# A change to a kernel

A Trainium2 kernel in Tile for eight cores. Each change is traced through the code before it is run; then its result is given, and at the end why.

## The inputs

From the reference program:

~~~python
D_MODEL = 1024
BATCH = 1
SEQ = 512
DEPTH = 2
CHUNK = 64
MEM_LEN = 256
POOL_GROUPS = 4
POOL_WINDOWS = (2, 4, 8, 16)
POOL_WIDTH = D_MODEL // 2
POOL_GC = POOL_WIDTH // POOL_GROUPS
N_HEADS = 8
HEAD_DIM = 64
ATTN_WIDTH = N_HEADS * HEAD_DIM
IDX_HEADS = 8
IDX_DIM = 64
TOPK_MAX = 256
Q_BLOCK = 128
ATTN_SCALE = HEAD_DIM ** -0.5
IDX_W_SCALE = (IDX_DIM ** -0.5) * (IDX_HEADS ** -0.5)
MEM_HEADS = 4
MEM_HEAD_DIM = 128
MEM_WIDTH = MEM_HEADS * MEM_HEAD_DIM
MEM_SCALE = MEM_HEAD_DIM ** -0.5
N_BRANCH = 3
REL_BUCKETS = 32
REL_MAX_DIST = 1024
EPS = 1e-6
NEG = -1e30
IN_SPLITS = (POOL_WIDTH, POOL_WIDTH,
             ATTN_WIDTH, ATTN_WIDTH, ATTN_WIDTH, ATTN_WIDTH,
             IDX_HEADS * IDX_DIM, IDX_DIM, IDX_HEADS,
             MEM_WIDTH, MEM_WIDTH,
             N_BRANCH * D_MODEL)
IN_COLS = sum(IN_SPLITS)
kernel_name = "hybrid_pool_dsa_mem_gated_trunk"
_drawn_inputs = setup_float32
def setup_float32(seed: int = 0) -> dict:
    key = jax.random.key(0)
    ks = jax.random.split(key, 14)
    f32 = jnp.float32
    nrm = lambda k, shape, scale: jax.random.normal(k, shape, f32) * scale
    return {
        "x": nrm(ks[0], (BATCH, SEQ, D_MODEL), 1.0),
        "mem": nrm(ks[1], (BATCH, MEM_LEN, D_MODEL), 1.0),
        "norm_g": 1.0 + nrm(ks[2], (DEPTH, D_MODEL), 0.02),
        "w_in": nrm(ks[3], (DEPTH, D_MODEL, IN_COLS), D_MODEL ** -0.5),
        "pool_w": nrm(ks[4], (DEPTH, POOL_GROUPS, POOL_GC, POOL_GC), POOL_GC ** -0.5),
        "pool_scale": 1.0 + nrm(ks[5], (DEPTH, POOL_WIDTH), 0.02),
        "mem_norm_g": 1.0 + nrm(ks[6], (DEPTH, D_MODEL), 0.02),
        "w_mem_kv": nrm(ks[7], (DEPTH, D_MODEL, 2 * MEM_WIDTH), D_MODEL ** -0.5),
        "w_branch": nrm(ks[8], (DEPTH, N_BRANCH, POOL_WIDTH, D_MODEL), POOL_WIDTH ** -0.5),
        "w_out": nrm(ks[9], (DEPTH, D_MODEL, D_MODEL), D_MODEL ** -0.5),
        "rel_bias": nrm(ks[10], (REL_BUCKETS, N_HEADS), 0.5),
        "final_g": 1.0 + nrm(ks[11], (D_MODEL,), 0.02),
    }
def setup_float32(seed=0):
    import zlib
    import numpy as np
    out = dict(_drawn_inputs(seed))
    spreads = {}
    factors = {'norm_g': 3.569, 'pool_scale': 6.372, 'mem_norm_g': 8.0, 'final_g': 2.829}
    for name, (base, spread) in spreads.items():
        noise = np.random.default_rng([zlib.crc32(name.encode()), seed]).standard_normal(out[name].shape)
        drawn = base * np.exp(spread * noise) if base else spread * noise
        out[name] = __import__('jax').numpy.asarray(drawn.astype(out[name].dtype))
    for name, factor in factors.items():
        out[name] = (out[name] * factor).astype(out[name].dtype)
    return out
def setup_inputs():
    return {k: jnp.asarray(v).astype(jnp.bfloat16) for k, v in setup_float32(0).items()}
~~~

## The kernel

This version passes the check below. Parts that the changes do not touch are left out, as marked.

~~~python
import math
from contextlib import ExitStack
import ml_dtypes
import numpy as np
import concourse.bass as bass
from concourse import mybir
from concourse.kernels.custom_comms.operand import DstId, remote_transfer
from concourse.libnrt import (
    TRN2_NUM_CORES_PER_NODE,
    PhysicalAddress,
    get_dma_mask_from_physical,
    logical_to_physical_core_id,
# ... lines 13 to 15 left out
AX = mybir.AxisListType
BF = mybir.dt.bfloat16
FH = mybir.dt.float16
F32 = mybir.dt.float32
ALL = ("core_a", "core_b", "hbm")
WINDOWS = (2, 4, 8, 16)
EPS = 1e-6
NEG = -1e30
# ... lines 24 to 30 stand in the diff
        "x": (None, ALL, None),
    }
def _rel_bucket(rel):
    half, max_exact = 16, 8
    n = np.abs(rel)
    nf = np.maximum(n, 1).astype(np.float32)
    large = max_exact + (
        np.log(nf / np.float32(max_exact)) / np.float32(math.log(1024 / max_exact)) * np.float32(half - max_exact)
# ... lines 39 to 41 left out
def _constants():
# ... lines 43 to 48 left out
    for c in range(8):
# ... lines 50 to 53 left out
        src = np.arange(64 + HALO)[:, None] - HALO
# ... lines 55 to 65 left out
def kernel(tc, ins, outs):
    nc = tc.nc
    pe, dve, act, pool, sp = nc.tensor, nc.vector, nc.scalar, nc.gpsimd, nc.sync
    x, mem, w_in = ins["x"], ins["mem"], ins["w_in"]
    out = outs[0]
    onehot_c, admidx_c, bands_c, ident_c = [nc.inline_tensor(a, n) for a, n in zip(
        _constants(), ["c_onehot", "c_admidx", "c_bands", "c_ident"])]
    tscr = nc.dram_tensor("t_scratch", [8, 576], BF)
    sync = mybir.DependencyInfo(mybir.DependencyClass.Sync, mybir.DependencyReason.DATA)
# ... lines 75 to 81 stand in the diff
        pl = es.enter_context(tc.psum_pool(name="pl", bufs=4))
        pm = es.enter_context(tc.psum_pool(name="pm", bufs=4))
        def mm_ps(shape, dt=F32):
            return pm.tile(shape, dt, name="mm", tag="mm")
        s8 = lambda ap: ap.rearrange("p (s f) -> p s f", s=8)
        L2 = range(2)
        loads = []
        def ld(dst, src, eng=sp, after=None):
            i = eng.dma_start(out=dst, in_=src)
            size = mybir.dt.size(dst.dtype) * math.prod(dst.shape)
            out_bytes = size
            for earlier, earlier_size in reversed(loads):
                out_bytes += earlier_size
                if out_bytes > WINDOW:
                    tc.add_manual_dep(i.ins, earlier.ins.name, sync, reason="bounded queue of loads")
                    break
            if after is not None:
                tc.add_manual_dep(i.ins, after.ins.name, sync, reason="load gives way")
            loads.append((i, size))
# ... lines 101 to 104 left out
        act.preload_act_table(AF.Exp)
        ident, rev, dupm = cbf[:, 0:128], cbf[:, 128:256], cbf[:, 256:512]
        grow = cst.tile([8, 128], BF, name="grow")
        sp.dma_start(out=grow[:], in_=ins["norm_g"][0, :].rearrange("(k p) -> k p", p=128))
        grow2 = cst.tile([32, 128], BF, name="grow2")
        zb = cst.tile([128, 512], BF, name="zb")
        dve.memset(zb[:], 0.0)
        ones = cst.tile([128, 128], F32, name="ones")
        dve.memset(ones[:], 1.0)
        mhalf = cst.tile([128, 2], F32, name="mhalf")
        dve.memset(mhalf[:], -0.5)
        eps = cst.tile([128, 1], F32, name="eps")
        dve.memset(eps[:], EPS)
        mean1 = cst.tile([128, 128], BF, name="mean1")
        dve.memset(mean1[:], 1.0 / 1024)
# ... lines 120 to 135 stand in the diff
            kw = dict(rearrange=pat) if a2a else dict(repeat=pat)
            n = cc.remote_dma_broadcast_einops(dst, src, remote_sem=s, **kw)
            cc.wait_inc(s, n, acquire=[dst])
        W = [dict() for _ in L2]
        def load_w(l, name, cols, c0, src=w_in, after=None, pieces=slice(None)):
            if name not in W[l]:
                W[l][name] = w1.tile([128, 8, cols], BF, name=f"w_{name}", tag=f"w_{name}")
            t = W[l][name]
            src = src[l, :, bass.ds(c0, cols)].rearrange("(k p) c -> p k c", p=128)
            n = 2 if cols == 128 else 4
            for i in list(range(n))[pieces]:
                r = slice(8 // n * i, 8 // n * (i + 1))
                ld(t[:, r], src[:, r], after=after)
# ... lines 149 to 158 stand in the diff
            for i in range(2):
                ld(t[:, 4 * i:4 * i + 4], src[:, 4 * i:4 * i + 4])
            W[0]["mkv"] = t
        def load_idx(l):
            t = w1.tile([128, 8, 584], BF, name="w_idx", tag="w_idx")
            src = w_in[l, :, C_IQ:C_IQ + 584].rearrange("(k p) c -> p k c", p=128)
            ld(t[:, :, 512:584], src[:, :, 512:584])
# ... lines 166 to 180 stand in the diff
            for i in range(8):
                ld(t[:, i], src[:, i])
            W[l]["out"] = t
        load_idx(0)
        pid = sp.partition_id()
        cfh = cst.tile([128, 512], FH, name="cfh")
        ident_h, i2, ident_half, i2_half, blk = cfh[:, 0:128], cfh[:, 128:192], cfh[:, 192:320], cfh[:, 320:384], cfh[:, 384:512]
# ... lines 188 to 194 stand in the diff
        sp.dma_start(out=grow2[24:32, :], in_=ins["pool_scale"][:, :].rearrange("l (g p) -> (l g) p", p=128))
        mem_sb = wk.tile([128, 2, 1024], BF, name="mem_sb", tag="gt")
        relb = cst.tile([32, 8], BF, name="relb")
        oh = cst.tile([32, 576], BF, name="oh")
        band = cst.tile([64 + HALO, 4, 64], FH, name="band")
        pw = cst.tile([128, 8, 128], BF, name="pw")
        swap32 = cst.tile([128, 128], F32, name="swap32")
# ... lines 202 to 226 stand in the diff
        ssq = cst.tile([64, 2], F32, name="ssq")
        g32 = cst.tile([128, 5, 8], F32, name="g32")
        ident32 = cst.tile([128, 128], F32, name="ident32")
        i64f = ident32[0:64, 0:64]
        iqbd = cst.tile([128, 4, 128], FH, name="iqbd")
        qbd = cst.tile([128, 4, 128], FH, name="qbd")
        lin_st = cst.tile([128, 8, 3, 80], FH, name="lin_st")
        pool.memset(iqbd[:], 0.0)
        pool.tensor_copy(ident32[:], ident)
        def warm(n, ps=None):
            if ps is None:
                ps = mm_ps([128, 512])
            for _ in range(n):
                pe.matmul(ps[:], zb[:, 0:128], zb[:], start=True, stop=True)
        wps = pl.tile([128, 512], F32, name="warm", tag="lg")
        warm(5, wps)
        xps = [pm.tile([128, 4, 64], BF, name=f"xps{j}", tag="mm") for j in range(2)]
        for k in range(8):
            pe.transpose(xps[k // 4][:, k % 4, :], x_sb[:, 128 * k:128 * k + 128], ident[0:64, 0:64])
        gps = pm.tile([128, 40], BF, name="gps", tag="mm")
# ... lines 247 to 268 left out
        mrs = cst.tile([128, 2], F32, name="mrs")
        mdg = cst.tile([128, 2, 128], FH, name="mdg")
        def mem_stats():
            for b in range(2):
                junk = wk.tile([128, 1024], BF, name="junk", tag="tmp" if b else "acc")
                if b:
                    act.activation(junk[:], mem_sb[:, b, :], AF.Square, accum_out=mrs[:, b:b + 1])
                else:
                    dve.tensor_tensor_reduce(junk[:], mem_sb[:, b, :], mem_sb[:, b, :], 1.0, 0.0, ALU.mult, ALU.add, mrs[:, b:b + 1])
            pool.tensor_scalar(mrs[:], mrs[:], 1.0 / 1024, EPS, ALU.mult, ALU.add)
            pool.tensor_tensor(mrs[:], mrs[:], mhalf[:], op=ALU.pow)
        def mem_diag():
# ... lines 281 to 287 stand in the diff
                    pe.matmul(ps[:, i, 128 * b:128 * b + 128], mem_sb[:, b, 128 * k:128 * k + 128], mdg[:, b, :], start=True, stop=True)
            return ps
        def mem_gain(k2, ps):
            for i in range(2):
                k = 2 * k2 + i
                if k2 % 2 == 0:
                    act.mul(memg(k), ps[:, i, :], g32[:, 3, k:k + 1])
                else:
                    dve.tensor_scalar(memg(k), ps[:, i, :], g32[:, 3, k:k + 1], None, ALU.mult)
        def mem_kv():
            ps = mm_ps([128, 2, 256])
            for i in range(2):
# ... lines 300 to 308 stand in the diff
            for h in range(4):
                for mb in range(2):
                    pe.transpose(ps[:, h, mb, :], mkv[l][:, 4 + h, 128 * mb:128 * mb + 128], ident_h)
            act.copy(mvT[:, 0:2], ps[:, 0:2])
            act.copy(mvT[:, 2:4], ps[:, 2:4])
        def setup_bias():
            tps = mm_ps([8, 512])
            tps2 = mm_ps([8, 64])
            pe.matmul(tps[:], relb[:], oh[:, 0:512], start=True, stop=True)
            pe.matmul(tps2[:], relb[:], oh[:, 512:576], start=True, stop=True)
            act.copy(tsb[:, 0:512], tps[:])
            act.copy(tsb[:, 512:576], tps2[:])
        ms = tm.tile([64, 1], F32, name="ms")
        dve.scalar_tensor_tensor(ms[:], ssq[:, 0:1], 1024 * EPS, ssq[:, 1:2], ALU.add, ALU.add)
# ... lines 323 to 333 left out
        for k in range(4):
            dve.tensor_scalar(xg[:, k], xps[0][:, k], g32[:, 0, k:k + 1], None, ALU.mult)
            act.mul(xg[:, 4 + k], xps[1][:, k], g32[:, 0, 4 + k:5 + k])
        h = scaled(bc)
        for l in L2:
            w = W[l]
            wi = w["idx"]
            ikp = mm_ps([128, 64])
            for hf in range(2):
                for k in range(8):
                    pe.matmul(ikp[64 * hf:64 * hf + 64, :], wi[:, k, 512:576], h[:, k, :], start=k == 0, stop=k == 7, tile_position=(0, 64 * hf))
            ik_own = wk.tile([128, 64], FH, name="ik_own")
            ik_done = act.copy(ik_own[:], ikp[:])
            send(ik_all[l][:], ik_own[:], pat="R p f -> S p R f")
            send(h_all[l][:], h[:], pat="R p k f -> S p R k f")
# ... lines 349 to 359 stand in the diff
                for hf in range(2):
                    c = slice(64 * hf, 64 * hf + 64)
                    pool.tensor_copy(rev[:, c], ident[:, c][:, ::-1])
                    pool.tensor_copy(swap32[:, c], ident[:, 64 - 64 * hf:128 - 64 * hf])
                    pool.tensor_copy(dupm[:, 128 * hf:128 * hf + 128].rearrange("p (a f) -> p a f", a=2), ident[:, c].unsqueeze(1).broadcast_to([128, 2, 64]))
                    pool.memset(blk[c, 64 - 64 * hf:128 - 64 * hf], 0.0)
                    pool.memset(blk[c, c], 1.0)
# ... lines 367 to 369 left out
            for j in range(2):
                iqp = mm_ps([128, 2, 64])
# ... lines 372 to 392 left out
            R = wk.tile([128, 4, 512], FH, name="R", tag="R")
            sps = mm_ps([128, 256])
            for t in range(4):
                sp_ = pl.tile([128, 512], F32, name="lg", tag="lg")
# ... lines 397 to 410 left out
            S = wk.tile([128, 256], F32, name="S")
            dve.tensor_tensor(S[:], sps[:], am[:], op=ALU.add)
            top = wk.tile([128, 128], F32, name="top")
            state = [S, 0]
            def tk(n):
                for _ in range(n):
                    cur, r = state
                    if r == 16:
                        return
                    dve.max(top[:, 8 * r:8 * r + 8], cur[:])
                    if r < 15:
                        nxt = wk.tile([128, 256], F32, name=f"cur{r % 2}")
# ... lines 423 to 478 stand in the diff
                pe.transpose(vps[:, t, :], lin[l][:, F_V + t, HALO:], ident_h)
# ... lines 480 to 486 stand in the diff
            u = wk.tile([64 + HALO, 4, 128], FH, name="u")
            act.copy(u[:], utp[:])
# ... lines 489 to 596 stand in the diff
                Ps[t] = Pall[:, t]
# ... lines 598 to 604 stand in the diff
            def sums(j):
                ri = tm.tile([128, 2], F32, name="ri")
                dve.reciprocal(ri[:], sm[:, 2 * j:2 * j + 2])
                ir = tm.tile([128, 2, 64], FH, name="ir")
                pool.tensor_tensor(ir[:], i2_half.unsqueeze(1).broadcast_to([128, 2, 64]), ri[:].unsqueeze(2).broadcast_to([128, 2, 64]), op=ALU.mult)
                return ir
            def spread_sums(ir):
                bz = pl.tile([128, 2, 64], F32, name="bz", tag="lg")
                pe.matmul(bz[:], blk, ir[:], start=True, stop=True)
                return bz
            def zscale(j, bz):
                dve.tensor_tensor(zr[:, 2 * j:2 * j + 2], zs[:, 2 * j:2 * j + 2], bz[:], op=ALU.mult)
            def values(t, yps):
                for hf in range(2):
                    for e in range(4):
                        pe.matmul(yps[64 * hf:64 * hf + 64, t % 2, :], v_all[l][:, 2 * e, 128 * t + 64 * hf:128 * t + 64 * hf + 64], PTs[t][:, e, 64 * hf:64 * hf + 64], start=e == 0, stop=e == 3, tile_position=(0, 64 * hf))
            def gated(j, yps):
# ... lines 622 to 654 stand in the diff
            values(2, y23)
            ps = mm_ps([128, 8, 64])
            def branch1(ks):
# ... lines 658 to 686 stand in the diff
                for op, (c0, n) in zip(ops, parts):
                    for oc in range(n):
                        for k in range(4 * kh, 4 * kh + 4):
                            c = 128 * (c0 + oc)
                            pe.matmul(op[:, oc, :], w["out"][:, k, c:c + 128], mg[:, k, :], start=k + oc == 0, stop=k + oc == 6 + n)
            for op, (c0, n) in zip(ops, parts):
                r = slice(c0, c0 + n)
                dve.scalar_tensor_tensor(xT[:, r], op[:], 0.5, xT[:, r], ALU.mult, ALU.add)
                act.activation(sq[:, r], xT[:, r], AF.Square)
                gain(1 if l == 0 else 2, r)
            if l == 0:
                msb = mm_ps([128, 64])
                for k in range(8):
                    pe.matmul(msb[:], mean1[:], sq[:, k, :], start=k == 0, stop=k == 7)
                warm(2)
                h = scaled(rsq(msb[:]))
            else:
                ms = mm_ps([128, 1])
                for hf in range(2):
# ... lines 706 to 712 stand in the diff
                for j in range(2):
                    pe.transpose(ps[64 * j:64 * j + 64, k, :], xg[:, 4 * j + 2 * i + k, :], ident32[:], tile_position=(0, 64 * j))
            if i == 0:
                act.mul(orow[:, 0:256], ps[:].rearrange("p k f -> p (k f)"), rs[:])
            else:
                dve.tensor_scalar(orow[:, 256:512], ps[:].rearrange("p k f -> p (k f)"), rs[:], None, ALU.mult)
        arrived = [sems.pop(0), sems.pop(0)]
        for arm in tc.SwitchCoreId([mybir.EngineType.Pool], n=4 * TRN2_NUM_CORES_PER_NODE):
# ... lines 721 to 725 left out
            cc.remote_dma_fused([remote_transfer(
                dst_ids=[DstId(rid=home.rid, pnc=home.pnc)], dma_engine_mask=masks[rank],
                remote_sem=arrived[rank // 4].sem, src=orow[:], dst=o_half[rank // 4][:, rank % 4, :])])
            if rank == 0:
                for j in range(2):
                    cc.wait_inc(arrived[j], sum(bin(m).count("1") for m in masks[4 * j:4 * j + 4]), acquire=[o_half[j][:]])
# ... lines 732 to 735 left out
~~~

## The check

Each version is built for the chip and then run in the instruction-level simulator with its race detector on. The run must end, and the outputs must be finite and agree with the reference within bounds. A version can fail by a data race, a semaphore race, a deadlock, NaN or inf, wrong values, a read of memory that it has not written, or a refusal by the build. The simulator fills memory that was never written with NaN and refuses most reads of bytes that still belong to an earlier tile. Tile gives a tile its slot at its first write; tiles of one tag take their slots in the order in which the code first writes them, while other ready work may be reordered; a deadlock over slots is found when the kernel is built. The race detector takes semaphore waits and drains, with what follows from them, as order. Queue order serves between TensorE's matmuls and transposes, except in the row-tile case below; on another engine it does not order a compute instruction's write after an earlier compute instruction's read, whatever the distance. It also counts as data races, when nothing orders them, two engines on one PSUM bank and 32-partition quadrant, reads included; two matmuls from different row tiles of one tiling mode into one bank and quadrant; and two Pool instructions in which different Q7 cores both read or both write the same 16 partitions, the cores being counted from each operand's start partition. A wait on an engine's compute instruction covers its earlier compute instructions. Most reads of SBUF or PSUM bytes last written under another tensor's name are refused, padding included.

## Change 1, to the kernel above

~~~diff
--- before.py
+++ after.py
@@ -24,7 +24,7 @@
 C_IQ, C_MQZ, C_G = 3072, 3656, 4680
 F_PU, F_PZ, F_Q, F_K, F_V, F_Z = 0, 4, 8, 12, 16, 20
 HALO = 16
-WINDOW = 1200 * 1024
+WINDOW = 800 * 1024
 GROUPS = [list(range(8))]
 def input_shard_spec():
     return {
@@ -75,7 +75,6 @@
     with ExitStack() as es:
         es.enter_context(tc.manual_schedule())
         cst = es.enter_context(tc.sbuf_pool(name="cst", bufs=1))
-        wp = es.enter_context(tc.sbuf_pool(name="wp", bufs=3))
         w1 = es.enter_context(tc.sbuf_pool(name="w1", bufs=1))
         wk = es.enter_context(tc.sbuf_pool(name="wk", bufs=1))
         tm = es.enter_context(tc.sbuf_pool(name="tm", bufs=2))
@@ -120,16 +119,17 @@
         ik_all = [cst.tile([128, 8, 64], FH, name=f"ik_all{l}") for l in L2]
         h_all = [cst.tile([128, 8, 8, 64], FH, name=f"h_all{l}") for l in L2]
         lin = [cst.tile([128, 24, 80], FH, name=f"lin{l}") for l in L2]
-        mqz = [cst.tile([128, 8, 64], FH, name=f"mqz{l}") for l in L2]
+        mqg = [cst.tile([128, 16, 64], FH, name=f"mqg{l}") for l in L2]
+        y_in = [cst.tile([128, 8, 4, 64], FH, name=f"y_in{l}") for l in L2]
+        parts2 = [cst.tile([128, 16, 64], FH, name=f"parts2{l}") for l in L2]
         mkv_all = cst.tile([128, 8, 2, 256], FH, name="mkv_all")
         mkv = [mkv_all[:, 4 * l:4 * l + 4].rearrange("p r i f -> p (r i) f") for l in L2]
         k_all = [cst.tile([128, 8, 4, 64], FH, name=f"k_all{l}") for l in L2]
         v_all = [cst.tile([128, 8, 512], FH, name=f"v_all{l}") for l in L2]
-        g_all = [cst.tile([128, 8, 3, 64], FH, name=f"g_all{l}") for l in L2]
         o_half = [cst.tile([128, 4, 512], BF, name=f"o_half{j}") for j in range(2)]
-        shared = [t[:] for l in L2 for t in (ik_all[l], h_all[l], lin[l], mqz[l], k_all[l], g_all[l])]
+        shared = [t[:] for l in L2 for t in (ik_all[l], h_all[l], lin[l], mqg[l], k_all[l], y_in[l], parts2[l])]
         shared += [v_all[l][0:64] for l in L2] + [o_half[0][:], o_half[1][:], mkv_all[:]]
-        cc = es.enter_context(tc.collective(replica_groups=GROUPS, shared_outs=shared, sems=17))
+        cc = es.enter_context(tc.collective(replica_groups=GROUPS, shared_outs=shared, sems=19))
         sems = list(cc.sems)
         def send(dst, src, a2a=False, pat=None):
             s = sems.pop(0)
@@ -149,10 +149,10 @@
                 after = None
         def load_lin(l, **kw):
             load_w(l, "lin", 384, pid * 384, **kw)
-        def load_mqz(l, after=None):
-            load_w(l, "mqz", 128, pid * 128 + C_MQZ, after=after)
-        def load_g(l):
-            load_w(l, "g", 384, pid * 384 + C_G)
+        def load_a(l, **kw):
+            load_w(l, "a", 256, pid * 256 + pid // 4 * 1024 + C_MQZ, **kw)
+        def load_b(l):
+            load_w(l, "b", 256, pid // 4 * 2048 + pid % 4 * 256 + C_G)
         def load_mkv():
             t = w1.tile([128, 8, 256], BF, name="w_mkv", tag="w_mkv")
             src = ins["w_mem_kv"][bass.ds(pid // 4, 1), :, bass.ds(pid % 4 * 256, 256)].rearrange("l (k p) c -> p (l k) c", p=128)
@@ -166,15 +166,16 @@
             for i in range(4):
                 ld(t[:, 2 * i:2 * i + 2, 0:512], src[:, 2 * i:2 * i + 2, 0:512], eng=act if l == 0 and i == 0 else sp)
             W[l]["idx"] = t
-        def load_br(l, bs, after=None, free=0):
-            for b in bs:
-                t = wp.tile([128, 4, 1024], BF, name=f"w_br{b}", tag="w_br")
-                src = ins["w_branch"][l, b, :, :].rearrange("(k p) c -> p k c", p=128)
-                for i in range(4):
-                    ld(t[:, i], src[:, i], after=None if i < free else after)
-                    if i >= free:
-                        after = None
-                W[l][f"br{b}"] = t
+        def load_br(l):
+            t = w1.tile([128, 4, 256], BF, name="w_br", tag="w_br")
+            ld(t[:], ins["w_branch"][l, bass.ds(pid // 4 * 2, 1), :, bass.ds(pid % 4 * 256, 256)].rearrange("b (k p) c -> p (b k) c", p=128))
+            W[l]["br"] = t
+        def load_br1(l):
+            t = w1.tile([128, 4, 1024], BF, name="w_br1", tag="w_br1")
+            src = ins["w_branch"][l, 1, :, :].rearrange("(k p) c -> p k c", p=128)
+            for i in range(4):
+                ld(t[:, i], src[:, i])
+            W[l]["br1"] = t
         def load_out(l):
             t = w1.tile([128, 8, 1024], BF, name="w_out", tag="w_out")
             src = ins["w_out"][l, :, :].rearrange("(k p) c -> p k c", p=128)
@@ -188,7 +189,7 @@
         am = cst.tile([128, 256], F32, name="am")
         amr = cst.tile([2, 384], F32, name="amr")
         ld(amr[:], admidx_c[bass.ds(pid, 1), :, :].rearrange("a h c -> (a h) c"))
-        load_lin(0, pieces=slice(0, 2))
+        load_a(0)
         sp.dma_start(out=grow2[0:8, :], in_=ins["norm_g"][1, :].rearrange("(k p) -> k p", p=128))
         sp.dma_start(out=grow2[8:16, :], in_=ins["final_g"][:].rearrange("(k p) -> k p", p=128))
         sp.dma_start(out=grow2[16:24, :], in_=ins["mem_norm_g"][bass.ds(pid // 4, 1), :].rearrange("l (k p) -> (l k) p", p=128))
@@ -202,25 +203,28 @@
         def load_pw(l):
             ld(pw[:, 4 * l:4 * l + 4], ins["pool_w"][l, :, :, :].rearrange("g p c -> p g c"))
         def load_rest():
-            load_lin(0, pieces=slice(2, 4), after=ik_done)
+            load_lin(0, after=ik_done)
             for b in range(2):
                 ld(mem_sb[:, b], mem[0, 128 * b:128 * b + 128, :])
             ld(relb[:], ins["rel_bias"][:, :])
             ld(oh[:], onehot_c[bass.ds(pid, 1), :, :].rearrange("a p c -> (a p) c"))
-            load_mqz(0)
             load_mkv()
-            load_g(0)
+            load_b(0)
             ld(band[:], bands_c[bass.ds(pid, 1), :, :, :].rearrange("a p b c -> (a p) b c"))
             load_pw(0)
         tsb = cst.tile([8, 576], BF, name="tsb")
         bias = cst.tile([128, 4, 512], BF, name="bias")
         def load_bias():
             ld(tscr[:, :], tsb[:])
-            load_br(0, (0,))
+            load_br(0)
             for t in range(4):
                 for h2 in range(2):
                     src = bass.AP(tscr, (2 * t + h2) * 576, [[1, 64], [1, 512]])
                     ld(bias[64 * h2:64 * h2 + 64, t, :], src)
+            load_br1(0)
+            load_out(0)
+            load_idx(1)
+            load_a(1)
         xT = cst.tile([128, 8, 64], F32, name="xT")
         xg = wk.tile([128, 8, 64], F32, name="xg")
         sq = wk.tile([128, 8, 64], BF, name="sq")
@@ -281,7 +285,7 @@
             for b in range(2):
                 dve.tensor_scalar(mdg[:, b, :], ident_h, mrs[:, b:b + 1], None, ALU.mult)
         def mem_turn(k2):
-            ps = mm_ps([128, 2, 256])
+            ps = pl.tile([128, 2, 256], F32, name="mt", tag="lg")
             for i in range(2):
                 for b in range(2):
                     k = 2 * k2 + i
@@ -300,9 +304,8 @@
                 for k in range(8):
                     pe.matmul(ps[:, i, :], W[0]["mkv"][:, k, 128 * i:128 * i + 128], memg(k), start=k == 0, stop=k == 7)
             own = wk.tile([128, 2, 256], FH, name="mkv_own")
-            done = act.copy(own[:], ps[:])
+            act.copy(own[:], ps[:])
             send(mkv_all[:], own[:], pat="R p i f -> S p R i f")
-            return done
         mvT = wk.tile([128, 4, 2, 128], FH, name="mvT")
         def mem_v(l):
             ps = pm.tile([128, 4, 2, 128], FH, name="mvp", tag="mm")
@@ -349,11 +352,12 @@
             if l == 0:
                 load_rest()
             else:
-                load_lin(1, pieces=slice(2, 4), after=ik_done)
-                load_mqz(1)
-                load_g(1)
+                load_lin(1, after=ik_done)
+                load_b(1)
                 load_pw(1)
-                load_br(1, (0, 2, 1))
+                load_br(1)
+                load_br1(1)
+                load_out(1)
             if l == 0:
                 for j in range(2):
                     act.copy(xT[:, 4 * j:4 * j + 4], xps[j][:])
@@ -423,56 +427,113 @@
                         dve.match_replace(nxt[:], top[:, 8 * r:8 * r + 8], cur[:], -3e38)
                         cur = nxt
                     state[:] = [cur, r + 1]
-            lps = [mm_ps([128, 512]) for _ in range(3)]
+            def proj(name, i):
+                ps = mm_ps([128, 512])
+                for k in range(8):
+                    pe.matmul(ps[:], w[name][:, k, 128 * i:128 * i + 128], h_all[l][:, :, k, :], start=k == 0, stop=k == 7)
+                return ps
+            mq_st = wk.tile([128, 8, 2, 64], FH, name="mq_st")
+            for i in range(2):
+                act.copy(mq_st[:, :, i, :], s8(proj("a", i)[:]))
+            send(mqg[l][:].rearrange("p (r i) f -> p r i f", i=2), mq_st[:], a2a=True, pat="R p S i f -> S p R i f")
+            if l == 0:
+                tk(7)
+                mem_stats()
+                tk(2)
+                mem_diag()
+                tk(1)
             for i in range(3):
-                for k in range(4):
-                    pe.matmul(lps[i][:], w["lin"][:, k, 128 * i:128 * i + 128], h_all[l][:, :, k, :], start=k == 0, stop=False)
-            if l == 0:
-                tk(1)
-                mem_stats()
-            for i in range(3):
-                ps = lps[i]
-                for k in range(4, 8):
-                    pe.matmul(ps[:], w["lin"][:, k, 128 * i:128 * i + 128], h_all[l][:, :, k, :], start=False, stop=k == 7)
+                ps = proj("lin", i)
                 act.copy(lin_st[:, :, i, HALO:], s8(ps[:]))
                 act.copy(lin_st[:, 1:8, i, 0:HALO], s8(ps[:])[:, 0:7, 64 - HALO:])
                 if l == 0 and i == 0:
-                    tk(2)
-                    mem_diag()
+                    pe.transpose(gps[:, 8:40], grow2[:], ident[0:32, 0:32])
+                    act.copy(g32[:, 1:5], gps[:, 8:40].rearrange("p (a k) -> p a k", a=4))
+                    setup_bias()
+                    load_bias()
+                if l == 0 and i == 1:
+                    for k2 in range(4):
+                        mem_gain(k2, mem_turn(k2))
             send(lin[l][:].rearrange("p (r i) f -> p r i f", i=3), lin_st[:], a2a=True, pat="R p S i f -> S p R i f")
             if l == 0:
-                pe.transpose(gps[:, 8:40], grow2[:], ident[0:32, 0:32])
-                act.copy(g32[:, 1:5], gps[:, 8:40].rearrange("p (a k) -> p a k", a=4))
-                setup_bias()
-                load_bias()
-                tk(1)
-                mts = [mem_turn(0), mem_turn(1)]
-                mem_gain(0, mts[0])
-                tk(1)
-                mem_gain(1, mts[1])
-                tk(1)
-            ps = mm_ps([128, 512])
-            for k in range(8):
-                pe.matmul(ps[:], w["mqz"][:, k, :], h_all[l][:, :, k, :], start=k == 0, stop=k == 7)
-            mqz_st = wk.tile([128, 512], FH, name="mqz_st")
-            act.copy(mqz_st[:], ps[:])
-            send(mqz[l][:], s8(mqz_st[:]), a2a=True, pat="R p S f -> S p R f")
-            if l == 0:
-                mts = [mem_turn(2), mem_turn(3)]
-                mem_gain(2, mts[0])
-                mem_gain(3, mts[1])
-                tk(1)
-            gt = wk.tile([128, 8, 3, 64], FH, name="gt", tag="gt")
-            def gates(i):
-                ps = mm_ps([128, 512])
-                for k in range(8):
-                    pe.matmul(ps[:], w["g"][:, k, 128 * i:128 * i + 128], h_all[l][:, :, k, :], start=k == 0, stop=k == 7)
-                act.activation(gt[:, :, i, :], s8(ps[:]), AF.Tanh, scale=0.5)
+                mem_kv()
+            tk(16)
+            tps = mm_ps([128, 128])
+            pe.matmul(tps[:], swap32[:], top[:, ::-1], start=True, stop=True)
+            tb = tm.tile([128, 128], F32, name="tb")
+            thr = tm.tile([128, 1], F32, name="thr")
+            dve.scalar_tensor_tensor(tb[:], top[:], 0.5 * NEG, tps[:], ALU.max, ALU.max)
+            dve.tensor_reduce(thr[:], tb[:], axis=AX.X, op=ALU.min)
+            M = wk.tile([128, 256], BF, name="M")
+            dve.tensor_scalar(M[:], S[:], thr[:], NEG, ALU.is_lt, ALU.mult)
             def own_tile(f):
                 return lin[l][:, f:f + 4, HALO:]
+            def tanh(src, nm="th"):
+                th = tm.tile([128, 4, 64], F32, name="th") if nm == "th" else wk.tile([128, 8, 64], FH, name=nm)
+                act.activation(th[:], src, AF.Tanh, scale=0.5)
+                return th
+            def silu2(th, src, nm):
+                o = wk.tile([128, 4, 64], F32, name=nm)
+                dve.scalar_tensor_tensor(o[:], th[:], 1.0, src, ALU.add, ALU.mult)
+                return o
+            gB = wk.tile([128, 2, 512], FH, name="gB")
+            def gates(i):
+                act.activation(gB[:, i, :], proj("b", i)[:], AF.Tanh, scale=0.5)
+            def mem_logits():
+                mlg = mm_ps([128, 2, 256])
+                for t in range(2):
+                    for hf in range(2):
+                        pe.matmul(mlg[64 * hf:64 * hf + 64, t, :], mqg[l][:, 2 * t + hf, :], mkv[l][:, 2 * t + hf, :], start=True, stop=True, tile_position=(0, 64 * hf))
+                nmx = tm.tile([128, 2], F32, name="nmx")
+                dve.tensor_reduce(nmx[:], mlg[:], axis=AX.X, op=ALU.max, negate=True)
+                nms = tm.tile([128, 2], F32, name="nms")
+                dve.tensor_scalar(nms[:], nmx[:], 128 ** -0.5, None, ALU.mult)
+                mP = wk.tile([128, 2, 256], FH, name="mP")
+                msum = tm.tile([128, 2], F32, name="msum")
+                for t in range(2):
+                    act.activation(mP[:, t, :], mlg[:, t, :], AF.Exp, bias=nms[:, t:t + 1], scale=128 ** -0.5, accum_out=msum[:, t:t + 1])
+                mri = tm.tile([128, 2], F32, name="mri")
+                dve.reciprocal(mri[:], msum[:])
+                mdiag = wk.tile([128, 2, 128], FH, name="mdiag")
+                for t in range(2):
+                    dve.tensor_scalar(mdiag[:, t, :], ident_half, mri[:, t:t + 1], None, ALU.mult)
+                return mP, mdiag
+            def mem_weights(mP, mdiag):
+                mpt = mm_ps([128, 2, 2, 128])
+                for t in range(2):
+                    for mb in range(2):
+                        pe.matmul(mpt[:, t, mb, :], mP[:, t, 128 * mb:128 * mb + 128], mdiag[:, t, :], start=True, stop=True)
+                mPT = wk.tile([128, 2, 2, 128], FH, name="mPT")
+                act.copy(mPT[:], mpt[:])
+                return mPT
+            y2 = wk.tile([128, 2, 4, 4, 64], FH, name="y2", tag="gt")
+            def spread_y(b):
+                dve.tensor_copy(y2[:, b, 1:4], y2[:, b, 0:1].broadcast_to([128, 3, 4, 64]))
+            def mem_values(mPT):
+                myp = mm_ps([128, 4, 64])
+                for hd in range(4):
+                    for mb in range(2):
+                        pe.matmul(myp[:, hd, :], mvT[:, hd, mb, :], mPT[:, hd // 2, mb, 64 * (hd % 2):64 * (hd % 2) + 64], start=mb == 0, stop=mb == 1)
+                dve.tensor_tensor(y2[:, 1, 0], myp[:], mzs[:], op=ALU.mult)
+                spread_y(1)
+            def pooled():
+                pps = mm_ps([128, 4, 64])
+                for g in range(4):
+                    pe.matmul(pps[:, g, :], u[:, g, :], band[:, g, :], start=True, stop=True)
+                pld = wk.tile([128, 4, 64], FH, name="pld")
+                act.copy(pld[:], pps[:])
+                return pld
+            def mixed(pld):
+                mxp = mm_ps([128, 4, 64])
+                for g in range(4):
+                    pe.matmul(mxp[:, g, :], pw[:, 4 * l + g, :], pld[:, g, :], start=True, stop=True)
+                dve.scalar_tensor_tensor(y2[:, 0, 0], mxp[:], 0.5, pzs[:], ALU.mult, ALU.mult)
+                spread_y(0)
+            if l == 1:
+                th_mz = tanh(mqg[l][:, 4:8, :])
+                mzs = silu2(th_mz, mqg[l][:, 4:8, :], "mzs")
+                mw = mem_logits()
             gates(0)
-            if l == 0:
-                load_br(0, (2, 1), mem_kv())
             send(k_all[l][:], own_tile(F_K), pat="R p t f -> S p R t f")
             vps = pm.tile([64, 4, 128], FH, name="vps", tag="mm")
             for t in range(4):
@@ -480,7 +541,6 @@
             v_own = wk.tile([64, 512], FH, name="v_own")
             act.copy(v_own[:], vps[:].rearrange("p t f -> p (t f)"))
             send(v_all[l][0:64], v_own[:], pat="R p f -> S p R f")
-            vmove = lambda: pool.tensor_copy(v_all[l][64:128, 0::2, :], v_all[l][0:64, 1::2, :])
             utp = pm.tile([64 + HALO, 4, 128], FH, name="utp", tag="mm")
             for g in range(4):
                 pe.transpose(utp[:, g, :], lin[l][:, F_PU + g, :], ident_h)
@@ -489,108 +549,43 @@
             for hf in range(2):
                 q = slice(64 * hf, 64 * hf + 64)
                 pool.tensor_scalar(qbd[q, :, 64 * hf:64 * hf + 64], lin[l][q, F_Q:F_Q + 4, HALO:], 0.125, None, ALU.mult)
-            def tanh(src):
-                th = tm.tile([128, 4, 64], F32, name="th")
-                act.activation(th[:], src, AF.Tanh, scale=0.5)
-                return th
-            def silu2(th, src, nm):
-                o = wk.tile([128, 4, 64], F32, name=nm)
-                dve.scalar_tensor_tensor(o[:], th[:], 1.0, src, ALU.add, ALU.mult)
-                return o
-            gates(1)
-            th_pz = tanh(own_tile(F_PZ))
-            pps = mm_ps([128, 4, 64])
-            for g in range(4):
-                pe.matmul(pps[:, g, :], u[:, g, :], band[:, g, :], start=True, stop=True)
-            pld = wk.tile([128, 4, 64], FH, name="pld")
-            act.copy(pld[:], pps[:])
-            if l == 0:
-                gates(2)
-            if l == 0:
+            pzs = silu2(tanh(own_tile(F_PZ)), own_tile(F_PZ), "pzs")
+            pool.tensor_tensor(pzs[:], pzs[:], g32[:, 4, 4 * l:4 * l + 4].unsqueeze(2).broadcast_to([128, 4, 64]), op=ALU.mult)
+            pld = pooled()
+            if l == 0:
+                mixed(pld)
+                gates(1)
+                th_mz = tanh(mqg[l][:, 4:8, :])
+                mzs = silu2(th_mz, mqg[l][:, 4:8, :], "mzs")
                 mem_v(0)
-            mlg = mm_ps([128, 2, 256])
-            for t in range(2):
-                for hf in range(2):
-                    pe.matmul(mlg[64 * hf:64 * hf + 64, t, :], mqz[l][:, 2 * t + hf, :], mkv[l][:, 2 * t + hf, :], start=True, stop=True, tile_position=(0, 64 * hf))
-            tk(14 - state[1])
-            pzs = silu2(th_pz, own_tile(F_PZ), "pzs")
-            pool.tensor_tensor(pzs[:], pzs[:], g32[:, 4, 4 * l:4 * l + 4].unsqueeze(2).broadcast_to([128, 4, 64]), op=ALU.mult)
-            nmx = tm.tile([128, 2], F32, name="nmx")
-            dve.tensor_reduce(nmx[:], mlg[:], axis=AX.X, op=ALU.max, negate=True)
-            nms = tm.tile([128, 2], F32, name="nms")
-            dve.tensor_scalar(nms[:], nmx[:], 128 ** -0.5, None, ALU.mult)
-            mP = wk.tile([128, 2, 256], FH, name="mP")
-            msum = tm.tile([128, 2], F32, name="msum")
-            for t in range(2):
-                act.activation(mP[:, t, :], mlg[:, t, :], AF.Exp, bias=nms[:, t:t + 1], scale=128 ** -0.5, accum_out=msum[:, t:t + 1])
-            th_mz = tanh(mqz[l][:, 4:8, :])
-            if l == 1:
-                gates(2)
-            tk(1)
-            mri = tm.tile([128, 2], F32, name="mri")
-            dve.reciprocal(mri[:], msum[:])
-            mdiag = wk.tile([128, 2, 128], FH, name="mdiag")
-            for t in range(2):
-                dve.tensor_scalar(mdiag[:, t, :], ident_half, mri[:, t:t + 1], None, ALU.mult)
-            send(g_all[l][:], gt[:], a2a=True, pat="R p S a f -> S p R a f")
-            gall = g_all[l][:].rearrange("p r i f -> p (r i) f")
-            tk(16)
-            vmove()
-            if l == 0:
-                load_out(0)
-                load_idx(1)
-                load_lin(1, pieces=slice(0, 2))
+                mw = mem_logits()
+                mPT = mem_weights(*mw)
             else:
-                load_out(1)
+                mPT = mem_weights(*mw)
+                mixed(pld)
+                mem_values(mPT)
+                gates(1)
             lgs = []
             for t in range(4):
                 lg = pl.tile([128, 512], F32, name="lg", tag="lg")
                 pe.matmul(lg[:], qbd[:, t, :], k_all[l][:, :, t, :], start=True, stop=False)
                 lgs.append(lg)
-            th_z = tanh(own_tile(F_Z))
-            mzs = silu2(th_mz, mqz[l][:, 4:8, :], "mzs")
-            mpt = mm_ps([128, 2, 2, 128])
-            for t in range(2):
-                for mb in range(2):
-                    pe.matmul(mpt[:, t, mb, :], mP[:, t, 128 * mb:128 * mb + 128], mdiag[:, t, :], start=True, stop=True)
-            mPT = wk.tile([128, 2, 2, 128], FH, name="mPT")
-            act.copy(mPT[:], mpt[:])
-            mxp = mm_ps([128, 4, 64])
-            for g in range(4):
-                pe.matmul(mxp[:, g, :], pw[:, 4 * l + g, :], pld[:, g, :], start=True, stop=True)
-            tps = mm_ps([128, 128])
-            pe.matmul(tps[:], swap32[:], top[:, ::-1], start=True, stop=True)
+            if l == 0:
+                mem_values(mPT)
+            send(y_in[l][:].rearrange("p r k f -> p r (k f)"), y2[:].rearrange("p b a k f -> p (b a) (k f)"), a2a=True, pat="R p S f -> S p R f")
+            zs = silu2(tanh(own_tile(F_Z)), own_tile(F_Z), "zs")
+            th1 = tanh(mqg[l][:, 8:16, :], "th1")
+            pool.tensor_copy(v_all[l][64:128, 0::2, :], v_all[l][0:64, 1::2, :])
             for t in range(4):
                 pe.matmul(lgs[t][:], rev, bias[:, t, :], start=False, stop=False)
-            zs = silu2(th_z, own_tile(F_Z), "zs")
-            yp = wk.tile([128, 4, 64], FH, name="yp")
-            dve.scalar_tensor_tensor(yp[:], mxp[:], 0.5, pzs[:], ALU.mult, ALU.mult)
-            tb = tm.tile([128, 128], F32, name="tb")
-            thr = tm.tile([128, 1], F32, name="thr")
-            dve.scalar_tensor_tensor(tb[:], top[:], 0.5 * NEG, tps[:], ALU.max, ALU.max)
-            dve.tensor_reduce(thr[:], tb[:], axis=AX.X, op=ALU.min)
-            M = wk.tile([128, 256], BF, name="M")
-            dve.tensor_scalar(M[:], S[:], thr[:], NEG, ALU.is_lt, ALU.mult)
             for t in range(4):
                 for hf in range(2):
                     pe.matmul(lgs[t][:, 256 * hf:256 * hf + 256], dupm[:, 128 * hf:128 * hf + 128], M[:], start=False, stop=hf == 1)
-            myp = mm_ps([128, 4, 64])
-            for hd in range(4):
-                for mb in range(2):
-                    pe.matmul(myp[:, hd, :], mvT[:, hd, mb, :], mPT[:, hd // 2, mb, 64 * (hd % 2):64 * (hd % 2) + 64], start=mb == 0, stop=mb == 1)
-            ym = wk.tile([128, 4, 64], FH, name="ym")
-            acc = wk.tile([128, 8, 64], FH, name="acc", tag="acc")
-            def branch(b, y, ps, ocs=range(8)):
-                for oc in ocs:
-                    for k in range(4):
-                        pe.matmul(ps[:, oc, :], w[f"br{b}"][:, k, 128 * oc:128 * oc + 128], y[:, k, :], start=k == 0, stop=k == 3)
-                return ps
             yT = wk.tile([128, 4, 64], FH, name="yT")
             zr = wk.tile([128, 4, 64], F32, name="zr")
             sm = tm.tile([128, 4], F32, name="sm")
             Pall = wk.tile([128, 4, 512], FH, name="Pall", tag="R")
             PTs, ptps, Ps = [None] * 4, [None] * 4, [None] * 4
-            tmp = wk.tile([128, 8, 64], FH, name="tmp", tag="tmp")
             def soft(t):
                 ng = tm.tile([128, 1], F32, name="ng")
                 dve.tensor_reduce(ng[:], lgs[t][:], axis=AX.X, op=ALU.max, negate=True)
@@ -598,7 +593,7 @@
                 act.activation(Ps[t], lgs[t][:], AF.Exp, bias=ng[:], accum_out=sm[:, t:t + 1])
             PTall = wk.tile([128, 4, 4, 128], FH, name="PTall", tag="gt")
             def turn(t, ptp):
-                ptps[t] = ptp if t < 2 else ptp[:]
+                ptps[t] = ptp
                 for i in range(4):
                     pe.transpose(ptps[t][:, i, :], Ps[t][:, 128 * i:128 * i + 128], ident_h)
                 PTs[t] = PTall[:, t]
@@ -622,33 +617,33 @@
                 dve.tensor_tensor(yT[:, 2 * j:2 * j + 2], yps[:], zr[:, 2 * j:2 * j + 2], op=ALU.mult)
             def copy(t, eng):
                 (eng.tensor_copy if eng is dve else eng.copy)(PTs[t], ptps[t])
+            for t in range(4):
+                soft(t)
+            pr = wk.tile([128, 8, 2, 64], FH, name="pr")
             ptp01 = pm.tile([128, 2, 4, 128], FH, name="ptp", tag="mm")
-            ps0 = branch(0, yp, mm_ps([128, 8, 64]))
-            soft(0)
-            soft(1)
-            dve.tensor_tensor(ym[:], myp[:], mzs[:], op=ALU.mult)
-            soft(2)
-            soft(3)
+            for i in range(2):
+                ps = mm_ps([128, 512])
+                for k in range(4):
+                    pe.matmul(ps[:], w["br"][:, k, 128 * i:128 * i + 128], y_in[l][:, :, k, :], start=k == 0, stop=k == 3)
+                dve.scalar_tensor_tensor(pr[:, :, i, :], s8(gB[:, i, :]), 1.0, s8(ps[:]), ALU.add, ALU.mult)
             turn(0, ptp01[:, 0])
             turn(1, ptp01[:, 1])
             copy(0, dve)
             copy(1, dve)
             ir0, ir1 = sums(0), sums(1)
-            ps2 = branch(2, ym, pl.tile([128, 8, 64], F32, name="br", tag="lg"), range(4))
+            send(parts2[l][:].rearrange("p (r i) f -> p r i f", i=2), pr[:], a2a=True, pat="R p S i f -> S p R i f")
             ptp2 = pm.tile([128, 4, 128], FH, name="ptp", tag="mm")
-            turn(2, ptp2)
+            turn(2, ptp2[:])
             copy(2, act)
-            branch(2, ym, ps2, range(4, 8))
-            y01 = mm_ps([128, 2, 64])
-            ptp3 = pm.tile([128, 4, 128], FH, name="ptp", tag="mm")
-            turn(3, ptp3)
+            ptp3 = pl.tile([128, 4, 128], FH, name="ptp3", tag="lg")
+            turn(3, ptp3[:])
             copy(3, act)
             act.preload_act_table_set("natural_log_exp_and_others")
-            dve.scalar_tensor_tensor(acc[:], gall[:, 0:8, :], 1.0, ps0[:], ALU.add, ALU.mult)
             bz0 = spread_sums(ir0)
+            bz1 = spread_sums(ir1)
+            y01 = mm_ps([128, 2, 64])
             values(0, y01)
             values(1, y01)
-            bz1 = spread_sums(ir1)
             zscale(0, bz0)
             gated(0, y01)
             y23 = pl.tile([128, 2, 64], F32, name="y23", tag="lg")
@@ -658,29 +653,25 @@
                 for k in ks:
                     for oc in range(8):
                         pe.matmul(ps[:, oc, :], w["br1"][:, k, 128 * oc:128 * oc + 128], yT[:, k, :], start=k + oc == 0, stop=k + oc == 10)
+            values(3, y23)
             branch1((0, 1))
-            values(3, y23)
             zscale(1, bz1)
             gated(1, y23)
             branch1((2, 3))
-            dve.scalar_tensor_tensor(tmp[:], gall[:, 16:24, :], 1.0, ps2[:], ALU.add, ALU.mult)
-            dve.tensor_tensor(acc[:], acc[:], tmp[:], op=ALU.add)
             if l == 0:
                 mem_v(1)
             else:
                 warm(2)
+            t1 = wk.tile([128, 8, 64], FH, name="t1")
+            for j in range(2):
+                r = slice(4 * j, 4 * j + 4)
+                dve.scalar_tensor_tensor(t1[:, r, :], th1[:, r, :], 1.0, ps[:, r, :], ALU.add, ALU.mult)
+            acc = wk.tile([128, 8, 64], FH, name="acc", tag="acc")
+            dve.tensor_tensor(acc[:], parts2[l][:, 0:8, :], parts2[l][:, 8:16, :], op=ALU.add)
             mg = wk.tile([128, 8, 64], FH, name="mg")
-            def merged(j):
-                r = slice(2 * j, 2 * j + 2)
-                dve.tensor_tensor(mg[:, r, :], t1s[j][:], acc[:, r, :], op=ALU.add)
-            t1s = []
-            for j in range(4):
-                t1 = tm.tile([128, 2, 64], FH, name="mgt")
-                dve.scalar_tensor_tensor(t1[:], gall[:, 8 + 2 * j:10 + 2 * j, :], 1.0, ps[:, 2 * j:2 * j + 2, :], ALU.add, ALU.mult)
-                t1s.append(t1)
-                if j:
-                    merged(j - 1)
-            merged(3)
+            for j in range(2):
+                r = slice(4 * j, 4 * j + 4)
+                dve.tensor_tensor(mg[:, r, :], t1[:, r, :], acc[:, r, :], op=ALU.add)
             parts = [(0, 4), (4, 2), (6, 2)]
             ops = [pl.tile([128, n, 64], F32, name="op", tag="lg") for _, n in parts]
             for kh in range(2):
@@ -706,7 +697,7 @@
                     for k in range(8):
                         pe.matmul(ms[64 * hf:64 * hf + 64, :], sq[:, k, :], mean1[:, 0:1], start=k == 0, stop=k == 7, tile_position=(0, 64 * hf))
         rs = rsq(ms[:])
-        orow = wk.tile([128, 512], BF, name="orow", tag="mqz_st")
+        orow = wk.tile([128, 512], BF, name="orow", tag="mq_st")
         for i in range(2):
             ps = mm_ps([128, 2, 128])
             for k in range(2):
~~~

### Trace

1. The diff, in order.
 - WINDOW goes from 1200 KiB to 800 KiB; pool `wp` goes.
 - Shared tiles: `mqz` and `g_all` give way to `mqg`, `y_in`, `parts2`; `sems` 17 to 19.
 - Loads: `load_a`, `load_b`, sliced `load_br`, `load_br1`; their calls move.
 - `mem_turn` moves to `pl` tag `lg`.
 - The layer body: `proj`, an earlier threshold and `M`, `y2` (tag `gt`), `gB`, `pr`, `th1`, `t1`; `ptp3` moves to `lg`.
 - `orow` takes tag `mq_st`.

2. Does 800 KiB leave a load waiting on a later one? `ld` walks only `reversed(loads)`, so each dependence points backward. In `load_idx(0)` the sizes are 147456 bytes, then four of 262144. At i=2, three pieces make 786432 of 819200, and adding 147456 passes it, so the wait is on the first load. At i=3 it is on the i=0 piece issued by `act`, an earlier instruction. No cycle.

3. Are there enough semaphores? Per layer the sends are ik, h, mqg, lin, k, v, y_in, parts2: 8, so 16. `mem_kv` adds 1 and `arrived` pops 2. The total is 19, and each send pops its own.

4. Column offsets. `load_a` for pid 0..3 starts at 3656+256·pid and ends at 4680: the mq and mz columns. For pid 4 it starts at 3656+1024+1024=5704=C_G+1024: gate 1. pid 7 ends at 6728. `load_b` for pid 0 starts at 4680 (gate 0), for pid 4 at 6728 (gate 2); pid 7 ends at 4680+2048+768+256=7752, which equals IN_COLS. No access out of bounds.

5. Layout of `mqg`. The receiver stores source R, piece i, at 2R+i. Indices 0..3 are mq, 4..7 mz, 8..15 gate 1. The readers use `2 * t + hf`, `4:8` and `8:16`. They match.

6. Layout of `y_in` and `parts2`. `y2` flattened as `(b a)` has 8 rows of 256 elements; core S takes b=S//4. `load_br` picks branch `pid // 4 * 2`, so b=0 meets branch 0 and b=1 branch 2, with columns 256·(S%4). `y2[:, 0, 0]` is the pooled value and `y2[:, 1, 0]` the memory value, as before with `yp` and `ym`. The product is 128 by 512 tokens in (r, f) order, the same order as `gB`. In `parts2`, 2R+i gives chunks 0..7 of branch 0 from cores 0..3 and 8..15 of branch 2. The final `acc` adds halves 0:8 and 8:16, equal to the old sum of two gated branches.

7. Are all of `y2`'s bytes written before its send? `mixed` writes `y2[:, 0, 0]`, `mem_values` writes `y2[:, 1, 0]`, and `spread_y` fills 1:4 for each b. In layer 0 `mixed(pld)` and `mem_values(mPT)` both precede the send; in layer 1 too. Source and destination of the copy are disjoint, and the broadcast shape 1 to 3 is right.

8. Tag `gt`, one slot: `mem_sb` 4096 bytes, `y2` 2·4·4·64·2=4096, `PTall` 4096. `mem_sb` is last read by `mem_turn(3)` after lin piece 1, before `mixed`. `y2` is last read by its send, before `copy(0, dve)` first writes `PTall`. Layer 1's `y2` follows layer 0's `values`. Each first write comes after the earlier tile's last accessor in code order, so the slot can be freed.

9. Weight slots with one buffer. `load_a(1)` and `load_idx(1)` sit in `load_bias`, called after lin piece 0 of layer 0. `proj("a", 0..1)` and the index matmuls are already emitted, so the writes wait only on earlier reads. `load_lin(1)`, `load_b(1)`, `load_br(1)`, `load_br1(1)` and `load_out(1)` run in layer 1, after every layer-0 reader. `W[0]["out"]`, `["br1"]` and `["br"]` are filled before use.

10. PSUM tag `mm`, four slots. `gps` stays live until its transpose after lin piece 0; beside it come `proj`'s bank, then `tps` and `tps2`: four at most. Later `proj`, `vps`, `utp`, `pps`, `mxp`, `mlg`, `mpt`, `myp` each have their reader emitted at once or soon after, with few overlapping. In the branch part two `ps` banks, `ptp01` and `ptp2` fit; the two `ps` are read by `dve` before `turn(0)`. Then `y01` and branch 1's `ps` reuse freed slots. No starvation.

11. PSUM tag `lg`. `lgs` fills all four until `soft(3)`, and all four softs now precede `ptp3`. Then `ptp3`, `bz0`, `bz1`, `y23` take four, each released before the three `op` tiles. `mem_turn` uses 2·256·4=2048 bytes, one bank, and each is drained by `mem_gain`. Nothing waits on itself.

12. Written-bits. Could a new `start=True` wipe an open group? Groups in `proj` and `br` own their bank and run k in order. The four `lgs` groups stay open across `myp` in layer 0, but that is another bank. In `y23`, `values(2)` ends before `values(3)` begins. The Trainium skill's PSUM page says `first_mm` clears a bank by quadrants, bits only, not data, so finished sums survive.

13. Pool order. `mem_stats` now has its Pool work behind the `mqg` exchange. That send needs only `mq_st`, copied by ACT from `proj`, which depends on no later Pool work. `sums(0)` and `sums(1)` precede the `parts2` send. The `v_all` move follows the `y_in` wait, and no core's `y_in` needs it. All cores send in one order, so no cross-core cycle.

14. Early reads. `g32[:, 1:5]` is written after lin piece 0; `mem_gain` reads row 3 after piece 1 and `pzs` row 4 later. `swap32` is set early in layer 0, before the moved threshold matmul. `tk(7)+tk(2)+tk(1)` is 10, and `tk(16)` stops at 16, so `top` is complete. Where `memg` lives is in left-out lines; nothing is assumed.

15. Operands. `pr`, `t1` and `mem_values` each have one PSUM input; Pool touches no PSUM. Per-partition bytes removed: `wp` 24576, the two weights 8192, the shared tiles 8192, small tiles 2560, total 43520. Added: weights 18432, shared 16384, `gB`, `pr`, `mq_st`, `th1`, `t1` 8192, total 43008. Space shrinks by 512.

16. Weighing: no fault was found. The riskiest new access is `PTall` taking the slot from which `y2` is sent; it closes because `send(y_in...)` is an accessor emitted before `copy(0, dve)`, so the release covers it. Some risk remains in the left-out lines. The version is expected to pass.

Verdict before the run: it passes the check (chance of passing: 84 in 100).

### Result

The version passed the check.

## Why change 1 passed

A near version was refused by the build:

~~~text
ValueError: Not enough space for pool "tm" with 5.1875 kb per partition, max_allocated=0 in MemoryType.SB. There was 2.03125 kb per partition left
Pool allocated at kernel.py:94
~~~

From that version to this one:

~~~diff
--- before.py
+++ after.py
@@ -507,5 +507,5 @@
                 act.copy(mPT[:], mpt[:])
                 return mPT
-            y2 = wk.tile([128, 2, 4, 4, 64], FH, name="y2")
+            y2 = wk.tile([128, 2, 4, 4, 64], FH, name="y2", tag="gt")
             def spread_y(b):
                 dve.tensor_copy(y2[:, b, 1:4], y2[:, b, 0:1].broadcast_to([128, 3, 4, 64]))
~~~

The version could most easily have broken on SBUF space, and `y2 = wk.tile([128, 2, 4, 4, 64], FH, name="y2", tag="gt")` keeps it inside.

`y2` takes 2·4·4·64·2 = 4096 bytes per partition. The `gt` slot is already that large for `mem_sb` (2·1024·2) and `PTall` (4·4·128·2), so the tag adds nothing. The rule comes from the language: tiles of one tag share `bufs` slots, sized to the largest, and `wk` has `bufs=1`.

The near version differs only in that tag. There `y2` had a slot of its own, and the build reported that pool `tm` needed 5.1875 KiB with 2.03125 left, a shortage of 3.15625 KiB. Giving back 4 KiB leaves 6.03125, so `tm` fits with 0.84375 KiB (864 bytes) over.

Sharing is safe because the three uses follow one another. `mem_turn(3)` reads `mem_sb` before `mixed(pld)` first writes `y2`. `send(y_in[l]...)` reads `y2` before `copy(0, dve)` first writes `PTall`. Layer 0's `values` come before layer 1's `y2`. Tile makes each new first write wait for the earlier tile's accessors.

The trace in hindsight. Steps 8 and 15 decided it: step 8 ordered the three users of `gt`, and step 15 charged `y2` no bytes. Recounted, 43520 removed and 43008 added, 512 saved, is right. The real margin of 864 bytes could be had from the build's message.

Step 13 is false in "The v_all move follows the y_in wait": `cc.wait_inc` by default executes nothing and holds no engine. Of the arrival counts, that move itself needs only the one that acquires `v_all[l][0:64]`; the conclusion stands.

Step 14 left `memg`'s place open, in lines left out. The pass settles that doubt for the simulator and the space sum for the build; it does not show the chip run (not run).

To carry over. When a change adds a large tile to a nearly full SBUF, check whether its tag lets it reuse a slot of at least its size, and then that every earlier user's last access, a send included, stands before the new first write, and the new tile's own last access before the next user's first write.
